# A change to a kernel

A Trainium2 kernel in raw Bass. Each change is traced through the code before it is run; then its result is given, and at the end why.

## The inputs

From the reference program:

~~~python
D_MODEL = 1024
BATCH = 1
SEQ = 256
DEPTH = 2
HEAD_DIM = 64
GLA_WIDTH = D_MODEL // 4
GLA_HEADS = GLA_WIDTH // HEAD_DIM
GLA_GATE_RANK = 16
GLA_GATE_TAU = 16.0
GLA_CHUNK = 16
SSD_WIDTH = D_MODEL // 2
SSD_HEADS = SSD_WIDTH // HEAD_DIM
SSD_GROUPS = 2
SSD_HEADS_PER_GROUP = SSD_HEADS // SSD_GROUPS
SSD_STATE = 64
SSD_CONV = 4
SSD_CHUNK = 64
SSD_XBC = SSD_WIDTH + 2 * SSD_GROUPS * SSD_STATE
RWKV_WIDTH = D_MODEL // 4
RWKV_HEADS = RWKV_WIDTH // HEAD_DIM
RWKV_DECAY_RANK = 64
RWKV_A_RANK = 64
RWKV_GATE_RANK = 128
RWKV_GN_EPS = 64e-5
MIX_WIDTH = GLA_WIDTH + SSD_WIDTH + RWKV_WIDTH
GLA_SPLITS = (GLA_WIDTH, GLA_WIDTH, GLA_WIDTH, GLA_WIDTH, GLA_GATE_RANK)
SSD_SPLITS = (SSD_WIDTH, SSD_XBC, SSD_HEADS)
RWKV_SPLITS = (RWKV_WIDTH, RWKV_WIDTH, RWKV_WIDTH, RWKV_DECAY_RANK, RWKV_A_RANK, RWKV_GATE_RANK)
GLA_COLS = sum(GLA_SPLITS)
SSD_COLS = sum(SSD_SPLITS)
RWKV_COLS = sum(RWKV_SPLITS)
N_IN = GLA_COLS + SSD_COLS + RWKV_COLS
N_EXPERTS = 16
TOP_K = 2
~~~

The reference program's inputs, by name, type and shape:

~~~text
x: float32 [1, 256, 1024]
w_in: float32 [2, 1024, 3352]
gla_w_alpha: float32 [2, 16, 256]
gla_b_alpha: float32 [2, 256]
gla_norm_g: float32 [2, 64]
ssd_conv_w: float32 [2, 4, 768]
ssd_conv_b: float32 [2, 768]
ssd_dt_bias: float32 [2, 8]
ssd_A_log: float32 [2, 8]
ssd_D: float32 [2, 8]
ssd_norm_g: float32 [2, 512]
rwkv_mu: float32 [2, 1024]
rwkv_w0: float32 [2, 256]
rwkv_w2: float32 [2, 64, 256]
rwkv_a0: float32 [2, 256]
rwkv_a2: float32 [2, 64, 256]
rwkv_g2: float32 [2, 128, 256]
rwkv_k_k: float32 [2, 256]
rwkv_k_a: float32 [2, 256]
rwkv_r_k: float32 [2, 4, 64]
rwkv_ln_g: float32 [2, 256]
rwkv_ln_b: float32 [2, 256]
w_out: float32 [2, 1024, 1024]
ln1_g: float32 [2, 1024]
ln1_b: float32 [2, 1024]
router_w: float32 [1024, 16]
router_b: float32 [16]
exp_w_gate: float32 [2, 16, 1024, 512]
exp_w_up: float32 [2, 16, 1024, 512]
exp_w_down: float32 [2, 16, 512, 1024]
ln2_g: float32 [2, 1024]
ln2_b: float32 [2, 1024]
~~~

## The kernel

This version passes the check below. Parts that the changes do not touch are left out, as marked.

~~~python
from contextlib import ExitStack
import concourse.bass as bass
import numpy as np
from concourse import mybir
ALU = mybir.AluOpType
ACT = mybir.ActivationFunctionType
AX = mybir.AxisListType
F32 = mybir.dt.float32
P = 128
HALF = 64
def hybrid_trunk(nc: bass.Bass, t: dict, out: bass.AP):
    L, D, N_IN = t["w_in"].shape
    S = t["x"].shape[1]
    TT = S // P
    KD = D // P
    NE = t["exp_w_gate"].shape[1]
    FF = t["exp_w_gate"].shape[3]
    FB = FF // P
    GW = t["gla_w_alpha"].shape[2]
    RANK = t["gla_w_alpha"].shape[1]
    SW = t["ssd_norm_g"].shape[1]
    SH = t["ssd_D"].shape[1]
    RW = t["rwkv_w0"].shape[1]
    HD = t["gla_norm_g"].shape[1]
    NH = GW // HD
    XBC = t["ssd_conv_w"].shape[2]
    TAPS = t["ssd_conv_w"].shape[1]
    XB = XBC // P
    NG = 4
    EPG = NE // NG
    CH = 64
    NC = S // CH
    ALPHA = float((2 * L) ** 0.25)
    EPS = 1e-5
    GN_EPS = 64e-5
    BCOL = 512
# ... lines 37 to 41 left out
    NSLOT = 4
# ... lines 43 to 61 left out
    index = {(l, name): n for n, (l, name, _) in enumerate(order)}
    landed, seen = [], [0] * NSLOT
# ... lines 64 to 67 left out
    for name, per in (("ssd_conv_w", TAPS * XB), ("ssd_conv_b", XB), ("rwkv_mu", 8), ("rwkv_w0", 2), ("rwkv_a0", 2),
                      ("rwkv_k_k", 2), ("rwkv_k_a", 2), ("rwkv_r_k", 2), ("gla_b_alpha", 2), ("ssd_norm_g", 4),
                      ("gla_norm_g", 1)):
        rows[name] = (n_rows, per)
        n_rows += L * per
    with ExitStack() as ctx:
        def sb(name, shape, dt=F32):
            return ctx.enter_context(nc.sbuf_tensor(name, shape, dt))
        class Signal:
            def __init__(self, name, per=1):
                self.sem, self.per, self.given = ctx.enter_context(nc.semaphore(name)), per, 0
            def __call__(self, l, n=None):
                return self.sem, l * self.per + (self.per if n is None else n)
        class Chain:
            def __init__(self, name):
                self.sem, self.n = ctx.enter_context(nc.semaphore(name)), 0
            def add(self, ins):
                ins.then_inc(self.sem, 1)
                self.n += 1
            def join(self, eng):
                eng.wait_ge(self.sem, self.n)
        bank = [ctx.enter_context(nc.psum_tensor(f"bank{i}", [P, 512], F32)) for i in range(8)]
# ... lines 90 to 96 stand in the diff
        tri_incl = sb("tri_incl", [P, P])
        tri_after = sb("tri_after", [P, P])
        chunk_mask = sb("chunk_mask", [P, 2, P])
        level_mask = sb("level_mask", [P, 6, P])
        level0_tm = sb("level0_tm", [P, P])
        scan_reset = sb("scan_reset", [P, S])
        vec_rows = sb("vec_rows", [P, P])
        vec = sb("vec", [P, n_rows])
        om_mu = sb("om_mu", [P, L * 8])
        om_ka = sb("om_ka", [P, L * 2])
        neg_w0 = sb("neg_w0", [P, L * 2])
        neg_a0 = sb("neg_a0", [P, L * 2])
        lr_w = sb("lr_w", [P, L, RW])
        g2_w = sb("g2_w", [P, L, RW])
        alpha_w = sb("alpha_w", [RANK, L, GW])
# ... lines 112 to 166 stand in the diff
        small_loaded = ctx.enter_context(nc.semaphore("small_loaded"))
        ln_loaded = Signal("ln_loaded", 2 * 32)
        gn_loaded = Signal("gn_loaded", 32)
        stored = ctx.enter_context(nc.semaphore("stored"))
        masks_done = ctx.enter_context(nc.semaphore("masks_done"))
        s_small = ctx.enter_context(nc.semaphore("s_small"))
        rows_zero = ctx.enter_context(nc.semaphore("rows_zero"))
        pool_step = ctx.enter_context(nc.semaphore("pool_step"))
# ... lines 175 to 206 stand in the diff
        def halves(h):
            return slice(HALF * (h % 2), HALF * (h % 2) + HALF), h // 2
        def tile_(j):
            return slice(P * j, P * j + P)
        def each(ap, n):
            return ap.unsqueeze(1).to_broadcast([P, n, ap.shape[-1]])
        def wide(ap, n):
# ... lines 214 to 219 stand in the diff
            return (lvl, inv)[q // 2][:, q % 2]
        def seg_w(q, i):
            return seg_w4(q)[:, i, :]
        def xdt(j):
            return inv_t[:, j].rearrange("p h s -> p (h s)")
        xw = b_cm[:].rearrange("p b s -> p (b s)")
        def gsc4(j):
            return sc[j][:].rearrange("p b s -> p (b s)").rearrange("p (h s) -> p h s", h=NH)
        def gsc(j, h):
            return gsc4(j)[:, h, :]
# ... lines 230 to 232 left out
        def _(sp):
            for j in range(TT):
                sp.dma_start(x_tm[:, j, :], t["x"][0, tile_(j), :]).then_inc(x_loaded, 16)
            sp.wait_ge(rows_zero, 1)
            for name, (at, per) in rows.items():
                src = t[name]
                if name == "gla_norm_g":
                    for h in range(2):
                        sp.dma_start(vec_rows[at:at + L, h * HD:(h + 1) * HD], src).then_inc(rows_loaded, 16)
# ... lines 242 to 248 left out
                sp.dma_start(vec_rows[at:at + L * per, :], flat).then_inc(rows_loaded, 16)
            for n, (l, name, parts) in enumerate(order):
                if n >= NSLOT:
                    sp.wait_ge(*done(*last_use(*order[n - NSLOT][:2])))
                for src, c in parts:
                    rows_n, cols = src.shape[1], src.shape[2]
                    dst = ring[:, n % NSLOT].rearrange("p k n -> p (k n)").rearrange("p (k n) -> p k n", k=rows_n)
                    sp.dma_start(dst[:, :, c:c + cols], src).then_inc(slot_full[n % NSLOT], 16)
            sp.wait_ge(*done("v_x2", L - 1))
            for j in range(TT):
                sp.dma_start(out[0, tile_(j), :], x_tm[:, j, :]).then_inc(stored, 16)
            sp.wait_ge(stored, 16 * TT)
        @block.gpsimd
        def _(pool):
            n = 0
            def step(ins):
                nonlocal n
                ins.then_inc(pool_step, 1)
                n += 1
                pool.wait_ge(pool_step, n)
            def keep(ap, base, pattern, mult, op=ALU.is_ge):
                step(G.affine_select(out=ap, in_=ap, compare_op=op, fill=0.0, base=base, pattern=pattern,
                                     channel_multiplier=mult))
            G.memset(vec_rows[:], 0.0).then_inc(rows_zero, 1)
            small = [(lr_w[0:HALF], t["rwkv_w2"].rearrange("l r c -> r l c")),
                     (lr_w[HALF:P], t["rwkv_a2"].rearrange("l r c -> r l c")),
                     (g2_w[:], t["rwkv_g2"].rearrange("l r c -> r l c")),
                     (alpha_w[:], t["gla_w_alpha"].rearrange("l r c -> r l c")),
                     (rout_w[:], t["router_w"].rearrange("(p k) e -> p k e", k=KD)),
                     (rout_b[:], t["router_b"].partition_broadcast(P))]
            for i, name in enumerate(("ssd_dt_bias", "ssd_A_log", "ssd_D")):
                for l in range(L):
                    small.append((ssd_small[:, i, l, :], t[name][l].partition_broadcast(P)))
# ... lines 282 to 288 stand in the diff
            keep(ident[:], 0, [[1, P]], -1)
            for h in range(2):
                keep(ident2[HALF * h:HALF * h + HALF, :], 0, [[-1, HD]], 1)
                keep(ident2[HALF * h:HALF * h + HALF, :], 0, [[1, HD]], -1)
            halves2 = head_ones[:].rearrange("p (b c) -> p b c", b=2)
            keep(halves2, 0, [[-HALF, 2], [0, HALF]], 1)
# ... lines 295 to 300 stand in the diff
                keep(m, i - 1, [[CH, 2], [1, CH]], -1)
            for j in range(6):
                m, nb = 2 ** j, P // 2 ** (j + 1)
                v = level_mask[:, j, :].rearrange("p (b h i) -> p b h i", h=2, i=m)[:, :, 1, :]
                step(G.memset(v, 1.0))
                keep(v, 0, [[-2 * m, nb], [0, m]], 1)
                keep(v, m - 1, [[2 * m, nb], [0, m]], -1)
            v = level0_tm[:].rearrange("p (b h) -> p b h", h=2)
            step(G.memset(v[:, :, 1], 0.0))
            keep(v[:, :, 0], -1, [[-2, P // 2]], 1)
            keep(v[:, :, 0], 1, [[2, P // 2]], -1)
            step(G.memset(scan_reset[:].rearrange("p (c i) -> p c i", i=CH)[:, :, 0], 0.0))
            for ap, value in ((ln_shift, 15 * float(np.log(2.0))), (eps_ln, EPS), (eps_gn, GN_EPS)):
                step(G.memset(ap[:], value))
            G.memset(unit_gain[:], 1.0).then_inc(masks_done, 1)
            for l in range(L):
                if l:
                    pool.wait_ge(*done("v_x2", l - 1))
                for which in range(2):
                    if which:
                        pool.wait_ge(*done("v_x1", l))
                    for i, name in enumerate(("ln1_g", "ln1_b") if which == 0 else ("ln2_g", "ln2_b")):
                        pool.dma_start(ln_vec[:, i, :], t[name][l].partition_broadcast(P)).then_inc(ln_loaded.sem, 16)
                    if which == 0:
                        for i, name in enumerate(("rwkv_ln_g", "rwkv_ln_b")):
                            pool.dma_start(gn_vec[:, i, :], t[name][l].partition_broadcast(P)) \
                                .then_inc(gn_loaded.sem, 16)
        @block.tensor
        def _(pe):
            def weights(l, name):
                n = index[l, name]
                pe.wait_ge(slot_full[n % NSLOT], landed[n])
                return ring[:, n % NSLOT]
# ... lines 334 to 373 left out
            for l in range(L):
                def proj(i):
                    project(l, i)
                if l == 0:
# ... lines 378 to 381 left out
                    T.transpose(bank[4][:, 0:P], vec_rows[:], ident[:]).then_inc(vec_turned, 1)
                    pe.wait_ge(small_loaded, 16 * (6 + 3 * L))
# ... lines 384 to 582 left out
                for j in range(TT):
                    pe.wait_ge(*done("v_w", l, 2 * j + 2))
                    pe.wait_ge(*done("s_xs", l, j + 1))
# ... lines 586 to 591 left out
                pe.wait_ge(*done("s_xs", l, 3))
                pe.wait_ge(*done("s_edge", l))
# ... lines 594 to 651 left out
                pe.wait_ge(*done("v_cat", l))
                pe.wait_ge(*done("s_cat", l))
                for hf in range(2):
                    w = weights(l, f"out{hf}")
                    for j in range(TT):
                        for b in range(KD):
                            m = T.matmul(bank[4 + 2 * hf + j][:], x_cm[:, b, tile_(j)], w[:, b, :], start=(b == 0),
                                         stop=(b == KD - 1))
                        inc(m, "t_mix")
                pe.wait_ge(*done("v_x1", l))
                for i in range(4):
                    for k in (2 * i, 2 * i + 1):
                        for j in range(TT):
                            m = T.transpose(bank[i][:, (k % 2) * S + P * j:(k % 2) * S + P * j + P],
                                            x_tm[:, j, k::KD], ident[:])
                    inc(m, "t_x1")
                pe.wait_ge(*done("s_x1", l))
                for j in range(TT):
                    for k in range(KD):
# ... lines 671 to 699 stand in the diff
        E_HALF = float(np.exp(-0.5))
        def conv_taps(l, i):
            for b in range(2):
                blk = 2 * (i - 4) + b
                for tap in range(TAPS - 1):
                    s = TAPS - 1 - tap
                    yield (xbc[:, blk, s:], bank[i % 2][:, b * S:b * S + S - s], vcol("ssd_conv_w", l, tap * XB + blk))
        @block.vector
        def _(dve):
            c = Chain("v_chain")
            def do(ins):
                c.add(ins)
                c.join(dve)
            def recip1(ap, plus=True):
                do(V.tensor_scalar(ap, ap, 1.0, None, ALU.add))
                return V.reciprocal(ap, ap)
            dve.wait_ge(vec_turned, 1)
            c.add(V.tensor_copy(vec[:], bank[4][:, 0:n_rows]))
            dve.wait_ge(small_loaded, 16 * (6 + 3 * L))
            c.join(dve)
            for dst, name, sc_, off in ((om_mu, "rwkv_mu", -1.0, 1.0), (om_ka, "rwkv_k_a", -1.0, 1.0),
                                        (neg_w0, "rwkv_w0", -1.0, 0.0), (neg_a0, "rwkv_a0", -1.0, 0.0)):
                at, per = rows[name]
# ... lines 723 to 731 left out
            def anchors(cum, an):
                v = cum.rearrange("p b (c i) -> p b c i", i=CH)
                do(V.tensor_copy(an[:, :, 0, :], v[:, :, :, CH // 2 - 1]))
                do(V.tensor_tensor(an[:, :, 1, :], v[:, :, :, CH - 1], an[:, :, 0, :], ALU.subtract))
                c.add(V.tensor_tensor(an[:, :, 2, 0:NC - 1], an[:, :, 1, 0:NC - 1], an[:, :, 0, 1:NC], ALU.add))
                do(V.tensor_copy(an[:, :, 2, NC - 1:NC], an[:, :, 1, NC - 1:NC]))
            def minus_anchor(out_, cum, an):
                for b in range(2):
                    i = V.tensor_tensor(out_[:, b].rearrange("p (c i) -> p c i", i=CH),
                                        cum[:, b].rearrange("p (c i) -> p c i", i=CH),
                                        wide(an[:, b, 0, :], CH), ALU.subtract)
                    if b == 0:
                        c.add(i)
# ... lines 745 to 757 stand in the diff
                    inc(V.bn_aggr(bn2[:, j, :], bn6[:, j].rearrange("p a b -> p (a b)")), "v_var")
                dve.wait_ge(ln_loaded.sem, 64 * l + 32 * (which + 1))
                for j in range(TT):
                    dve.wait_ge(*done("s_rstd", l, 2 * which + j + 1))
                    do(V.tensor_scalar(x_tm[:, j], x_tm[:, j], bn2[:, j, 0:1], bn2[:, j, 1:2], ALU.subtract, ALU.mult))
                    do(V.tensor_tensor(x_tm[:, j], x_tm[:, j], ln_vec[:, 0], ALU.mult))
                    ins = V.tensor_tensor(x_tm[:, j], x_tm[:, j], ln_vec[:, 1], ALU.add)
                inc(ins, "v_x1" if which == 0 else "v_x2")
            for l in range(L):
# ... lines 767 to 839 left out
                dve.wait_ge(*done("t_proj", l, 8))
# ... lines 841 to 877 left out
                def gla_qk():
                    dve.wait_ge(*done("s_expl", l))
# ... lines 880 to 948 left out
                for j in range(TT):
                    dve.wait_ge(*done("s_xs", l, j + 1))
# ... lines 951 to 957 left out
                dve.wait_ge(*done("s_edge", l))
# ... lines 959 to 961 left out
                dve.wait_ge(*done("t_sssd", l))
# ... lines 963 to 965 left out
                for j in range(TT):
                    dve.wait_ge(*done("t_gsc", l, j + 1))
                    inc(V.tensor_tensor(gsc4(j), bank[(4, 7)[j]][:].rearrange("p (h s) -> p h s", h=NH),
                                        each(chunk_mask[:, 1, :], NH), ALU.mult), "v_gsc")
                dve.wait_ge(*done("t_sgla", l))
# ... lines 971 to 988 left out
                dve.wait_ge(*done("s_gnr", l))
                dve.wait_ge(gn_loaded.sem, 32 * (l + 1))
# ... lines 991 to 1021 left out
                for j in range(TT):
                    dve.wait_ge(*done("s_rssd", l, j + 1))
# ... lines 1024 to 1030 left out
                dve.wait_ge(*done("t_ygla", l))
# ... lines 1032 to 1035 left out
                dve.wait_ge(*done("s_rgla", l))
                do(V.tensor_tensor(yc, yc, wide(rr, HD), ALU.mult))
                for j in range(TT):
                    ins = V.tensor_tensor(heads[:, j, 0:GW], sc[2][:, j], gla_vg[:, j, GW:], ALU.mult)
                    if j == 0:
                        c.add(ins)
                c.join(dve)
                inc(ins, "v_heads")
                for i in (1, 3):
                    dve.wait_ge(*done("t_cat", l, i + 1))
                    for b in range(2):
# ... lines 1047 to 1055 stand in the diff
                score, sel = rt[:, 1], rt[:, 2]
                do(recip1(score))
                do(V.tensor_tensor(sel, score, each(rout_b[:], TT), ALU.add))
                s4 = sel.rearrange("p j (g k) -> p (j g) k", k=EPG)
                pr = rt[:, 3:5].rearrange("p a j e -> p (a j e)")[:, 0:6 * TT * NG].rearrange("p (k m) -> p k m", k=6)
                n = 0
                for a in range(EPG):
                    for b in range(a + 1, EPG):
                        c.add(V.tensor_tensor(pr[:, n, :], s4[:, :, a], s4[:, :, b], ALU.add))
                        n += 1
                c.join(dve)
                gs = rg[:, 0].rearrange("p j g -> p (j g)")
                do(V.tensor_reduce(gs, pr.rearrange("p k m -> p m k"), AX.X, ALU.max))
                beat = rg[:, 1]
# ... lines 1070 to 1079 left out
                do(V.tensor_scalar(beat, beat, 0.5, None, ALU.is_lt))
                rank = rt[:, 3]
                do(V.memset(rank, 0.0))
                r4 = rank.rearrange("p j (g k) -> p (j g) k", k=EPG)
                t4 = rt[:, 4].rearrange("p j (g k) -> p (j g) k", k=EPG)
                for a in range(EPG):
                    if a:
                        do(V.tensor_tensor(t4[:, :, 0:a], s4[:, :, a:a + 1].to_broadcast([P, TT * NG, a]), s4[:, :, 0:a], ALU.is_gt))
                        do(V.tensor_tensor(r4[:, :, 0:a], r4[:, :, 0:a], t4[:, :, 0:a], ALU.add))
                    if a < EPG - 1:
                        do(V.tensor_tensor(t4[:, :, a + 1:], s4[:, :, a:a + 1].to_broadcast([P, TT * NG, EPG - 1 - a]),
# ... lines 1091 to 1122 stand in the diff
        def _(act):
            c = Chain("s_chain")
            def do(ins):
                c.add(ins)
                c.join(act)
            def flat(p):
                return p.rearrange("p b s -> p (b s)")
            def silu_arg(out_, in_, name):
                return inc(A.activation(out_, in_, ACT.Exp, scale=-1.0), name)
            A.preload_act_table_set("natural_log_exp_and_others")
            act.wait_ge(small_loaded, 16 * (6 + 3 * L))
            A.activation(ssd_small[:, 1], ssd_small[:, 1], ACT.Exp).then_inc(s_small, 1)
            for l in range(L):
# ... lines 1136 to 1141 left out
                for i in range(4):
                    act.wait_ge(*done("t_proj", l, i + 1))
                    for b in range(2):
                        k = 2 * i + b
                        ins = A.activation(rwc[:, k, :], bank[i % 2][:, b * S:b * S + S], ACT.Copy,
                                           scale=om_mu[:, l * 8 + k:l * 8 + k + 1])
                    inc(ins, "s_mu")
                def conv(i):
                    act.wait_ge(*done("t_proj", l, i + 1))
                    for b in range(2):
                        blk = 2 * (i - 4) + b
                        ins = A.activation(xbc[:, blk, :], bank[i % 2][:, b * S:b * S + S], ACT.Identity,
                                           scale=vcol("ssd_conv_w", l, (TAPS - 1) * XB + blk), bias=vcol("ssd_conv_b", l, blk))
# ... lines 1155 to 1204 left out
                for i, (name, dst) in enumerate((("s_qk", gla_q), ("s_qk", gla_k))):
                    act.wait_ge(*done("t_proj", l, 9 + i))
# ... lines 1207 to 1221 left out
                def vg(i):
                    act.wait_ge(*done("t_proj", l, 11 + i))
                    inc(A.activation(gla_vg[:, i], bank[i % 2][:], ACT.Copy), "s_vg")
                def zz(i):
                    act.wait_ge(*done("t_proj", l, 13 + i))
# ... lines 1227 to 1251 left out
                act.wait_ge(*done("t_gkt", l))
# ... lines 1253 to 1270 left out
                for i in (0, 2):
                    act.wait_ge(*done("t_cat", l, i + 1))
                    for b in range(2):
                        inc(A.activation(x_cm[:, 2 * i + b, :], bank[i][:, b * S:b * S + S], ACT.Copy,
                                         scale=cat_gain(l, 2 * i + b)), "s_cat")
                def ln_rstd(which):
                    for j in range(TT):
                        act.wait_ge(*done("v_var", l, 2 * which + j + 1))
                        rstd(bn2[:, j, 1:2], bn2[:, j, 1:2], 1, eps_ln, "s_rstd")
                ln_rstd(0)
                for i in range(4):
                    act.wait_ge(*done("t_x1", l, i + 1))
                    inc(A.activation(x_cm[:, 2 * i:2 * i + 2, :], bank[i][:].rearrange("p (k s) -> p k s", k=2),
# ... lines 1284 to 1297 stand in the diff
        "exp_w_up", "exp_w_down", "ln2_g", "ln2_b"]
def kernel(**inputs):
    import numpy as _np
    import concourse.bacc as _bacc
    from concourse import mybir as _mybir
    from concourse.bass_utils import run_bass_kernel_spmd as _run
    nc = _bacc.Bacc("TRN2", target_bir_lowering=False, num_devices=1)
    arrays, aps = {}, {}
    for name in _INS:
# ... lines 1307 to 1309 left out
    shape = inputs["x"].shape
# ... lines 1311 to 1314 left out
~~~

## The check

Each version is built for the chip and then run in the instruction-level simulator with its race detector on. The run must end, and the outputs must be finite and agree with the reference within bounds. A version can fail by a data race, a semaphore race, a deadlock, NaN or inf, wrong values, a read of memory that it has not written, or a refusal by the build. The simulator fills memory that was never written with NaN and refuses most reads of bytes that still belong to an earlier tile.

## Change 1, to the kernel above

~~~diff
--- before.py
+++ after.py
@@ -90,7 +90,6 @@
         ring = sb("ring", [P, NSLOT, KD, BCOL])
         x_tm = sb("x_rows", [P, TT, D])
         x_cm = sb("x_cm", [P, KD, S])
-        heads = sb("heads", [P, TT, D])
         ident = sb("ident", [P, P])
         ident2 = sb("ident2", [P, HD])
         head_ones = sb("head_ones", [P, P])
@@ -112,55 +111,78 @@
         rout_w = sb("rout_w", [P, KD, NE])
         rout_b = sb("rout_b", [P, NE])
         ln_vec = sb("ln_vec", [P, 2, D])
-        gn_vec = sb("gn_vec", [P, 2, RW])
         ssd_small = sb("ssd_small", [P, 3, L, SH])
-        gla_q = sb("gla_q", [P, 2, S])
-        gla_k = sb("gla_k", [P, 2, S])
-        gla_kt = sb("gla_kt", [P, TT, GW])
-        gla_vg = sb("gla_vg", [P, TT, 2 * GW])
-        z_tm = sb("z_rows", [P, TT, SW])
-        xbc = sb("xbc", [P, XB, S])
-        alr = sb("alr", [RANK, S])
-        dt = sb("dt", [P, TT, SH])
-        da = sb("da", [P, TT, SH])
-        dte = sb("dte", [P, 4, SH])
-        big = sb("big", [P, 16 * S])
-        rwc = big[:, 0:8 * S].rearrange("p (b s) -> p b s", b=8)
-        fac = [big[:, (8 + 2 * i) * S:(10 + 2 * i) * S].rearrange("p (b s) -> p b s", b=2) for i in range(4)]
-        gmat = big[:].rearrange("p (t h x y s) -> p t h x y s", t=TT, h=NH, x=2, y=2)
-        sc = [sb(f"sc{i}", [P, 2, S]) for i in range(4)]
-        tmq = sb("tmq", [P, TT, 3, RW])
-        a_w1 = sb("a_w1", [P, TT, NH, 2, HD])
-        b_cm = sb("b_cm", [P, 2, S])
-        k_cm = sb("k_cm", [P, 2, S])
-        ar_cm = sb("ar_cm", [P, 2, 2, S])
-        anchor = sb("anchor", [P, 2, 3, NC])
-        anchor_g = sb("anchor_g", [P, 2, 3, NC])
-        inv = sb("inv", [P, TT, NH, P])
-        inv_t = sb("inv_t", [P, TT, NH, P])
-        lvl = sb("lvl", [P, TT, NH, P])
-        tm_t = sb("tm_t", [P, 2, 2, HD])
-        g_tm = sb("g_rows", [P, TT, RW])
-        st_rw = sb("st_rw", [P, 2, NC, HD])
-        st_gla = sb("st_gla", [P, 2, NC, HD])
-        st_ssd = sb("st_ssd", [P, 4 * HD])
-        bonus = sb("bonus", [P, TT, NH])
-        g_silu = sb("g_silu", [P, TT, GW])
-        b_tm = sb("b_tm", [P, P])
         unit_gain = sb("unit_gain", [P, 1])
         ln_shift = sb("ln_shift", [P, 1])
         eps_ln = sb("eps_ln", [P, 1])
         eps_gn = sb("eps_gn", [P, 1])
-        gn = sb("gn", [P, 2, TT, NH])
-        rms = sb("rms", [P, TT, NH])
         rms_s = sb("rms_s", [P, TT, 2])
         bn6 = sb("bn6", [P, TT, 2, 6])
         bn2 = sb("bn2", [P, TT, 2])
         rt = sb("rt", [P, 6, TT, NE])
         rg = sb("rg", [P, 4, TT, NG])
         gate = sb("gate", [P, TT, NE])
-        he = big[:, 0:FB * S].rearrange("p (b s) -> p b s", b=FB)
-        sil = [big[:, (4 + i) * S:(5 + i) * S] for i in range(4)]
+        tri_before = sb("tri_before", [P, P])
+        all_ones = sb("all_ones", [P, P])
+        slot_row = sb("slot_row", [P, P])
+        pos = sb("pos", [P, TT, NE])
+        crowded = sb("crowded", [P, 1], mybir.dt.int32)
+        mixers = ExitStack()
+        def mx(name, shape):
+            return mixers.enter_context(nc.sbuf_tensor(name, shape, F32))
+        heads = mx("heads", [P, TT, D])
+        gn_vec = mx("gn_vec", [P, 2, RW])
+        gla_q = mx("gla_q", [P, 2, S])
+        gla_k = mx("gla_k", [P, 2, S])
+        gla_kt = mx("gla_kt", [P, TT, GW])
+        gla_vg = mx("gla_vg", [P, TT, 2 * GW])
+        z_tm = mx("z_rows", [P, TT, SW])
+        xbc = mx("xbc", [P, XB, S])
+        alr = mx("alr", [RANK, S])
+        dt = mx("dt", [P, TT, SH])
+        da = mx("da", [P, TT, SH])
+        dte = mx("dte", [P, 4, SH])
+        big = mx("big", [P, 16 * S])
+        rwc = big[:, 0:8 * S].rearrange("p (b s) -> p b s", b=8)
+        fac = [big[:, (8 + 2 * i) * S:(10 + 2 * i) * S].rearrange("p (b s) -> p b s", b=2) for i in range(4)]
+        gmat = big[:].rearrange("p (t h x y s) -> p t h x y s", t=TT, h=NH, x=2, y=2)
+        sc = [mx(f"sc{i}", [P, 2, S]) for i in range(4)]
+        tmq = mx("tmq", [P, TT, 3, RW])
+        a_w1 = mx("a_w1", [P, TT, NH, 2, HD])
+        b_cm = mx("b_cm", [P, 2, S])
+        k_cm = mx("k_cm", [P, 2, S])
+        ar_cm = mx("ar_cm", [P, 2, 2, S])
+        anchor = mx("anchor", [P, 2, 3, NC])
+        anchor_g = mx("anchor_g", [P, 2, 3, NC])
+        inv = mx("inv", [P, TT, NH, P])
+        inv_t = mx("inv_t", [P, TT, NH, P])
+        lvl = mx("lvl", [P, TT, NH, P])
+        tm_t = mx("tm_t", [P, 2, 2, HD])
+        g_tm = mx("g_rows", [P, TT, RW])
+        st_rw = mx("st_rw", [P, 2, NC, HD])
+        st_gla = mx("st_gla", [P, 2, NC, HD])
+        st_ssd = mx("st_ssd", [P, 4 * HD])
+        bonus = mx("bonus", [P, TT, NH])
+        g_silu = mx("g_silu", [P, TT, GW])
+        b_tm = mx("b_tm", [P, P])
+        gn = mx("gn", [P, 2, TT, NH])
+        rms = mx("rms", [P, TT, NH])
+        mixers.close()
+        F32R = mybir.dt.float32r
+        w_hi = [sb(f"w_hi{i}", [P, 4, BCOL], F32R) for i in range(3)]
+        w_lo = [sb(f"w_lo{i}", [P, 4, BCOL], F32R) for i in range(3)]
+        x_hi = sb("x_hi", [P, TT, D], F32R)
+        x_lo = sb("x_lo", [P, TT, D], F32R)
+        xg_hi = sb("xg_hi", [P, KD, P], F32R)
+        xg_lo = sb("xg_lo", [P, KD, P], F32R)
+        y_hi = sb("y_hi", [P, D], F32R)
+        y_lo = sb("y_lo", [P, D], F32R)
+        pick = [sb(f"pick{i}", [P, TT, P], F32R) for i in range(2)]
+        pick_t = sb("pick_t", [P, S], F32R)
+        act_g = sb("act_g", [P, BCOL])
+        he = sb("he", [P, BCOL])
+        he_t = sb("he_t", [P, FB, P])
+        g_slot = sb("g_slot", [P, 1])
         slot_full = [ctx.enter_context(nc.semaphore(f"slot_full{i}")) for i in range(NSLOT)]
         x_loaded = ctx.enter_context(nc.semaphore("x_loaded"))
         rows_loaded = ctx.enter_context(nc.semaphore("rows_loaded"))
@@ -175,32 +197,37 @@
         vec_turned = ctx.enter_context(nc.semaphore("vec_turned"))
         vec_ready = ctx.enter_context(nc.semaphore("vec_ready"))
         SIG = {}
+        STEPS = dict(t_gather=1, t_gslot=1, t_use=4, t_he=1, t_down=1, t_scat=1,
+                     v_pick=1, v_gslot=1, v_wlo=4, v_he=1, v_xglo=1, v_ylo=1,
+                     s_whi=4, s_silu=1, s_xghi=1, s_het=2, s_yhi=1)
         for name, per in dict(
                 t_x=4, t_x1=4, t_proj=14, t_lowrank=4, t_turned=5, t_pair=8, t_ltm=2, t_mv=2, t_lp=10, t_inv=10, t_xa=2,
                 t_q=1, t_carry=1, t_srw=3, t_yrw=1, t_glaz=1, t_ssd_tm=3, t_edge=1, t_cb=1, t_seg=4, t_yssd=3,
-                t_sssd=1, t_gkt=1, t_gsc=2, t_sgla=1, t_ygla=1, t_cat=4, t_mix=4, t_route=1, t_gu=FB * NE, t_down=NE,
+                t_sssd=1, t_gkt=1, t_gsc=2, t_sgla=1, t_ygla=1, t_cat=4, t_mix=4, t_route=1, t_slots=1,
                 v_proj=8, v_gates=2, v_ssmax=1, v_decay=1, v_ratio=1, v_bonus=1, v_kcm=1, v_bcm=1, v_rcm=1,
                 v_pair=8, v_inv0=2, v_lvl=10, v_inv=10, v_q=1, v_carry=1, v_srw=3, v_gz=1, v_gcum=1, v_gqk=1,
                 v_xbc=3, v_dt=1, v_da=1, v_lhs=4, v_w=4, v_xdt=2, v_xw=1, v_sssd=1, v_yssd=2,
                 v_gsc=2, v_sgla=3, v_gnvar=1, v_glasum=1, v_heads=3, v_var=4, v_x1=1, v_logit=1,
- v_he=FB * NE, v_acc=NE, v_x2=1, v_cat=4,
+ v_sel=1, v_flag=1, v_xlo=1, v_x2=1, v_cat=4,
                 s_x=4, s_x1=4, s_route=1, s_mu=4, s_conv=3, s_low=2, s_sq=1, s_ez=1, s_ea=1, s_g=1, s_norm=1, s_e=3, s_turned=5,
                 s_mv=2, s_lp=10, s_xa=2, s_qk=2, s_vg=2, s_z=2, s_gln=1, s_ge=1, s_silx=3, s_dtl=1, s_seg=4,
-                s_edge=1, s_xs=3, s_rssd=2, s_gnr=1, s_rgla=1, s_cat=4, s_rstd=4, s_eg=FB * NE, s_expl=1,
+                s_edge=1, s_xs=3, s_rssd=2, s_gnr=1, s_rgla=1, s_cat=4, s_rstd=4, s_xhi=1, s_expl=1,
                 s_silg=1, s_silz=2).items():
             SIG[name] = Signal(name, per)
+        for name, per in STEPS.items():
+            SIG[name] = Signal(name, per * 2 * NE)
         def done(name, l, n=None):
             assert n is None or 1 <= n <= SIG[name].per
             return SIG[name](l, n)
-        def inc(ins, name):
-            SIG[name].given += 1
-            return ins.then_inc(SIG[name].sem, 1)
+        def inc(ins, name, by=1):
+            SIG[name].given += by
+            return ins.then_inc(SIG[name].sem, by)
         def last_use(l, name):
             kind = name.rstrip("0123456789")
             e = int(name[len(kind):] or 0)
             n = {"rw": 2 * e + 2, "xbc": 2 * e + 6, "qk": 10, "vg": 12, "z": 14, "out": 2 * e + 2,
-                 "gate": (e + 1) * FB, "up": (e + 1) * FB, "down": e + 1}[kind]
-            return {"out": "t_mix", "gate": "t_gu", "up": "t_gu", "down": "t_down"}.get(kind, "t_proj"), l, n
+                 "gate": 8 * e + 6, "up": 8 * e + 8, "down": 2 * e + 2}[kind]
+            return {"out": "t_mix", "gate": "v_wlo", "up": "v_wlo", "down": "t_down"}.get(kind, "t_proj"), l, n
         def vcol(name, l, b):
             at, per = rows[name]
             return vec[:, at + l * per + b:at + l * per + b + 1]
@@ -214,6 +241,187 @@
             return ap.unsqueeze(2).to_broadcast([P, ap.shape[1], n])
         V, A, T, G = nc.vector, nc.scalar, nc.tensor, nc.gpsimd
         block = ctx.enter_context(nc.Block())
+        CROWD = P + 0.5
+        b_gate, b_up, b_y = bank[4], bank[5], (bank[6], bank[7])
+        def two_ways(eng, l, emit):
+            eng.wait_ge(*done("v_flag", l))
+            flag = eng.value_load(crowded[0:1, 0:1], min_val=0, max_val=1)
+            for rounds, value in ((1, 0), (2, 1)):
+                with eng.If(flag == value):
+                    emit(rounds)
+        def experts_t(pe, weights, l, rounds):
+            N = NE * rounds
+            def at(name, n):
+                return done(name, l, n * 2 // rounds)
+            def gather(n):
+                if n:
+                    pe.wait_ge(*at("s_yhi", n))
+                    pe.wait_ge(*at("v_ylo", n))
+                pe.wait_ge(*at("v_pick", n + 1))
+                for k in range(KD):
+                    o = b_y[k // 4][:, (k % 4) * P:(k % 4) * P + P]
+                    for j in range(TT):
+                        for x in (x_hi, x_lo):
+                            m = T.matmul(o, x[:, j, k::KD], pick[n % 2][:, j, :], start=(j == 0 and x is x_hi),
+                                         stop=(j == TT - 1 and x is x_lo))
+                inc(m, "t_gather", 2 // rounds)
+            def scatter(n):
+                pe.wait_ge(*at("s_het", 2 * n + 2))
+                pe.wait_ge(*at("s_yhi", n + 1))
+                pe.wait_ge(*at("v_ylo", n + 1))
+                for j in range(TT):
+                    for hf in range(2):
+                        for y in (y_hi, y_lo):
+                            m = T.matmul(bank[2 * j + hf][:], pick_t[:, tile_(j)], y[:, hf * 512:hf * 512 + 512],
+                                         start=(n == 0 and y is y_hi), stop=(n == N - 1 and y is y_lo))
+                inc(m, "t_scat", 2 // rounds)
+            pe.wait_ge(*done("s_xhi", l))
+            pe.wait_ge(*done("v_xlo", l))
+            gather(0)
+            for n in range(N):
+                e = n // rounds
+                pe.wait_ge(*at("s_het", 2 * n)) if n else None
+                for j in range(TT):
+                    m = T.matmul(b_up[:, 0:1], pick[n % 2][:, j, :].bitcast(F32), gate[:, j, e:e + 1], start=(j == 0),
+                                 stop=(j == TT - 1))
+                inc(m, "t_gslot", 2 // rounds)
+                pe.wait_ge(*at("s_xghi", n + 1))
+                pe.wait_ge(*at("v_xglo", n + 1))
+                for q in range(4):
+                    if q == 2:
+                        pe.wait_ge(*at("v_gslot", n + 1))
+                    pe.wait_ge(*at("s_whi", 4 * n + q + 1))
+                    pe.wait_ge(*at("v_wlo", 4 * n + q + 1))
+                    i = (4 * n + q) % 3
+                    for k in range(4):
+                        kk = 4 * (q % 2) + k
+                        for t3, (x, w) in enumerate(((xg_hi, w_hi[i]), (xg_hi, w_lo[i]), (xg_lo, w_hi[i]))):
+                            m = T.matmul((b_gate, b_up)[q // 2][:], x[:, kk, :], w[:, k, :], start=(kk == 0 and t3 == 0),
+                                         stop=(kk == KD - 1 and t3 == 2))
+                    inc(m, "t_use", 2 // rounds)
+                if n + 1 < N:
+                    gather(n + 1)
+                if n:
+                    scatter(n - 1)
+                pe.wait_ge(*at("v_he", n + 1))
+                for fb in range(FB):
+                    T.transpose(b_gate[:, fb * P:fb * P + P], he[:, fb::FB], ident[:])
+                for j in range(TT):
+                    m = T.transpose(b_up[:, tile_(j)], pick[n % 2][:, j, :].bitcast(F32), ident[:])
+                inc(m, "t_he", 2 // rounds)
+                w = weights(l, f"down{e}").rearrange("p a b -> p (a b)").rearrange("p (b n) -> p b n", b=FB)
+                pe.wait_ge(*at("s_het", 2 * n + 1))
+                if n + 1 < N:
+                    pe.wait_ge(*at("s_xghi", n + 2))
+                    pe.wait_ge(*at("v_xglo", n + 2))
+                for hf in range(2):
+                    for fb in range(FB):
+                        m = T.matmul(b_y[hf][:], he_t[:, fb, :], w[:, fb, hf * 512:hf * 512 + 512], start=(fb == 0),
+                                     stop=(fb == FB - 1))
+                inc(m, "t_down", 2 // rounds)
+            scatter(N - 1)
+        def split_order(N):
+            first = [0, 1, 2]
+            return first, [[4 * n + 3, 4 * n + 4, 4 * n + 5, 4 * n + 6] for n in range(N)]
+        def half_block(l, q, rounds):
+            n, i = divmod(q, 4)
+            b = index[l, f"{'gate' if i < 2 else 'up'}{n // rounds}"]
+            return b, ring[:, b % NSLOT, 4 * (i % 2):4 * (i % 2) + 4, :]
+        def experts_s(act, l, rounds):
+            N = NE * rounds
+            def at(name, n):
+                return done(name, l, n * 2 // rounds)
+            def w_split(q):
+                if q >= 4 * N:
+                    return
+                if q >= 3:
+                    act.wait_ge(*at("t_use", q - 2))
+                b, w = half_block(l, q, rounds)
+                act.wait_ge(slot_full[b % NSLOT], landed[b])
+                inc(A.activation(w_hi[q % 3][:], w, ACT.Copy), "s_whi", 2 // rounds)
+            def x_split(n):
+                act.wait_ge(*at("t_gather", n + 1))
+                for i in range(2):
+                    m = A.activation(xg_hi[:, 4 * i:4 * i + 4], b_y[i][:].rearrange("p (k s) -> p k s", k=4), ACT.Copy)
+                inc(m, "s_xghi", 2 // rounds)
+            first, later = split_order(N)
+            x_split(0)
+            for q in first:
+                w_split(q)
+            for n in range(N):
+                if n:
+                    act.wait_ge(*at("t_down", n))
+                    for i in range(2):
+                        m = A.activation(y_hi[:, i * 512:i * 512 + 512], b_y[i][:], ACT.Copy)
+                    inc(m, "s_yhi", 2 // rounds)
+                for q in later[n][:3]:
+                    w_split(q)
+                act.wait_ge(*at("t_use", 4 * n + 4))
+                inc(A.activation(act_g[:], b_gate[:], ACT.Silu), "s_silu", 2 // rounds)
+                if n + 1 < N:
+                    x_split(n + 1)
+                act.wait_ge(*at("t_he", n + 1))
+                inc(A.activation(he_t[:], b_gate[:].rearrange("p (b s) -> p b s", b=FB), ACT.Copy), "s_het", 2 // rounds)
+                inc(A.activation(pick_t[:], b_up[:, 0:S], ACT.Copy), "s_het", 2 // rounds)
+                w_split(later[n][3])
+            act.wait_ge(*at("t_down", N))
+            for i in range(2):
+                m = A.activation(y_hi[:, i * 512:i * 512 + 512], b_y[i][:], ACT.Copy)
+            inc(m, "s_yhi", 2 // rounds)
+        def experts_v(dve, l, rounds):
+            N = NE * rounds
+            def at(name, n):
+                return done(name, l, n * 2 // rounds)
+            def w_split(q):
+                if q >= 4 * N:
+                    return
+                b, w = half_block(l, q, rounds)
+                dve.wait_ge(*at("s_whi", q + 1))
+                inc(V.tensor_tensor(w_lo[q % 3][:], w, w_hi[q % 3][:].bitcast(F32), ALU.subtract), "v_wlo", 2 // rounds)
+            def x_split(n):
+                dve.wait_ge(*at("s_xghi", n + 1))
+                for i in range(2):
+                    m = V.tensor_tensor(xg_lo[:, 4 * i:4 * i + 4], b_y[i][:].rearrange("p (k s) -> p k s", k=4),
+                                        xg_hi[:, 4 * i:4 * i + 4].bitcast(F32), ALU.subtract)
+                inc(m, "v_xglo", 2 // rounds)
+            def y_split(n):
+                dve.wait_ge(*at("s_yhi", n + 1))
+                for i in range(2):
+                    cs = slice(i * 512, i * 512 + 512)
+                    m = V.tensor_tensor(y_lo[:, cs], b_y[i][:], y_hi[:, cs].bitcast(F32), ALU.subtract)
+                inc(m, "v_ylo", 2 // rounds)
+            def picks(n):
+                if n >= N:
+                    return
+                if n >= 2:
+                    dve.wait_ge(*at("t_he", n - 1))
+                e, r = divmod(n, rounds)
+                for j in range(TT):
+                    m = V.tensor_scalar(pick[n % 2][:, j, :], slot_row[:], float(P * r), pos[:, j, e:e + 1], ALU.add,
+                                        ALU.is_equal)
+                inc(m, "v_pick", 2 // rounds)
+            first, later = split_order(N)
+            picks(0)
+            picks(1)
+            x_split(0)
+            for q in first:
+                w_split(q)
+            for n in range(N):
+                if n:
+                    y_split(n - 1)
+                dve.wait_ge(*at("t_gslot", n + 1))
+                inc(V.tensor_copy(g_slot[:], b_up[:, 0:1]), "v_gslot", 2 // rounds)
+                for q in later[n][:3]:
+                    w_split(q)
+                dve.wait_ge(*at("s_silu", n + 1))
+                dve.wait_ge(*at("v_gslot", n + 1))
+                inc(V.scalar_tensor_tensor(out=he[:], in0=act_g[:], scalar=g_slot[:, 0:1], in1=b_up[:], op0=ALU.mult,
+                                           op1=ALU.mult), "v_he", 2 // rounds)
+                if n + 1 < N:
+                    x_split(n + 1)
+                picks(n + 2)
+                w_split(later[n][3])
+            y_split(N - 1)
         def seg_in(q, i):
             return sc[q][:].rearrange("p b s -> p (b s)")[:, tile_(i)]
         def seg_w4(q):
@@ -282,7 +490,7 @@
             for dst, src in small:
                 pool.dma_start(dst, src).then_inc(small_loaded, 16)
             n_small = len(small)
-            for m in (ident, ident2, head_ones, tri_incl, tri_after, chunk_mask, level_mask, level0_tm, scan_reset):
+            for m in (ident, ident2, head_ones, tri_incl, tri_after, tri_before, all_ones, chunk_mask, level_mask, level0_tm, scan_reset):
                 one = 0.0 if m is level_mask else 1.0
                 step(G.memset(m[:], one))
             keep(ident[:], 0, [[-1, P]], 1)
@@ -295,6 +503,8 @@
             keep(halves2, HALF - 1, [[HALF, 2], [0, HALF]], -1)
             keep(tri_incl[:], 0, [[1, P]], -1)
             keep(tri_after[:], -1, [[-1, P]], 1)
+            keep(tri_before[:], -1, [[1, P]], -1)
+            step(G.iota(slot_row[:], [[1, P]], base=0, channel_multiplier=0, allow_small_or_imprecise_dtypes=True))
             for i in range(2):
                 m = chunk_mask[:, i, :].rearrange("p (b c) -> p b c", b=2)
                 keep(m, 0, [[-CH, 2], [0, CH]], 1)
@@ -671,29 +881,14 @@
                         m = T.matmul(bank[4][:, j * NE:j * NE + NE], x_cm[:, k, tile_(j)], rout_w[:, k, :],
                                      start=(k == 0), stop=(k == KD - 1))
                 inc(m, "t_route")
-                for e in range(NE):
-                    wg, wu = weights(l, f"gate{e}"), weights(l, f"up{e}")
-                    for fb in range(FB):
-                        n = e * FB + fb
-                        if n >= 4:
-                            pe.wait_ge(*done("v_he", l, n - 3))
-                        for i, w in enumerate((wg, wu)):
-                            for k in range(KD):
-                                m = T.matmul(bank[n % 4][:, i * S:i * S + S], w[:, k, fb::FB], x_cm[:, k, :],
-                                             start=(k == 0), stop=(k == KD - 1))
-                        inc(m, "t_gu")
-                    w = weights(l, f"down{e}").rearrange("p a b -> p (a b)").rearrange("p (b n) -> p b n", b=FB)
-                    if e:
-                        pe.wait_ge(*done("v_acc", l, e))
-                    else:
-                        pe.wait_ge(*done("v_logit", l))
-                    pe.wait_ge(*done("v_he", l, (e + 1) * FB))
-                    for j in range(TT):
-                        for hf in range(2):
-                            for fb in range(FB):
-                                m = T.matmul(bank[4 + 2 * j + hf][:], he[:, fb, tile_(j)],
-                                             w[:, fb, hf * 512:hf * 512 + 512], start=(fb == 0), stop=(fb == FB - 1))
-                    inc(m, "t_down")
+                pe.wait_ge(*done("v_sel", l))
+                sel = rt[:, 3]
+                T.matmul(bank[5][:, 0:NE], tri_before[:], sel[:, 0], start=True, stop=True)
+                T.matmul(bank[5][:, NE:2 * NE], tri_before[:], sel[:, 1], start=True, stop=False)
+                T.matmul(bank[5][:, NE:2 * NE], all_ones[:], sel[:, 0], start=False, stop=True)
+                T.matmul(bank[5][:, 2 * NE:3 * NE], all_ones[:], sel[:, 0], start=True, stop=False)
+                inc(T.matmul(bank[5][:, 2 * NE:3 * NE], all_ones[:], sel[:, 1], start=False, stop=True), "t_slots")
+                two_ways(pe, l, lambda rounds: experts_t(pe, weights, l, rounds))
                 if l < L - 1:
                     pe.wait_ge(*done("v_x2", l))
                     turn_x(l + 1)
@@ -745,13 +940,16 @@
                 return i
             def layer_norm(l, which):
                 for j in range(TT):
-                    if which == 0:
-                        for hf in range(2):
+                    for hf in range(2):
+                        if which == 0:
                             dve.wait_ge(*done("t_mix", l, 2 * hf + j + 1))
-                            cs = slice(hf * 512, hf * 512 + 512)
-                            c.add(V.scalar_tensor_tensor(out=x_tm[:, j, cs], in0=x_tm[:, j, cs], scalar=ALPHA,
-                                                         in1=bank[4 + 2 * hf + j][:], op0=ALU.mult, op1=ALU.add))
-                        c.join(dve)
+                        else:
+                            dve.wait_ge(*done("t_scat", l))
+                        cs = slice(hf * 512, hf * 512 + 512)
+                        c.add(V.scalar_tensor_tensor(out=x_tm[:, j, cs], in0=x_tm[:, j, cs], scalar=ALPHA,
+                                                     in1=bank[4 + 2 * hf + j if which == 0 else 2 * j + hf][:],
+                                                     op0=ALU.mult, op1=ALU.add))
+                    c.join(dve)
                     for hf in range(2):
                         c.add(V.bn_stats(bn6[:, j, hf, :], x_tm[:, j, hf * 512:hf * 512 + 512]))
                     c.join(dve)
@@ -1047,9 +1245,6 @@
                         inc(V.tensor_scalar(x_cm[:, 2 * i + b, :], bank[i][:, b * S:b * S + S], cat_gain(l, 2 * i + b),
                                             None, ALU.mult), "v_cat")
                 layer_norm(l, 0)
-                dve.wait_ge(*done("t_x1", l))
-                for j in range(TT):
-                    c.add(V.tensor_scalar(x_tm[:, j], x_tm[:, j], ALPHA, None, ALU.mult))
                 dve.wait_ge(*done("t_route", l))
                 inc(V.tensor_copy(rt[:, 0].rearrange("p j e -> p (j e)"), bank[4][:, 0:TT * NE]), "v_logit")
                 dve.wait_ge(*done("s_route", l))
@@ -1091,32 +1286,21 @@
                                            s4[:, :, a + 1:], ALU.is_ge))
                         do(V.tensor_tensor(r4[:, :, a + 1:], r4[:, :, a + 1:], t4[:, :, a + 1:], ALU.add))
                 do(V.tensor_scalar(rank, rank, 1.5, None, ALU.is_lt))
-                do(V.tensor_tensor(r4, r4, wide(beat.rearrange("p j g -> p (j g)"), EPG), ALU.mult))
+                inc(V.tensor_tensor(r4, r4, wide(beat.rearrange("p j g -> p (j g)"), EPG), ALU.mult), "v_sel")
+                dve.wait_ge(*done("v_sel", l))
                 do(V.tensor_tensor(gate[:], rank, score, ALU.mult))
                 do(V.tensor_reduce(rms_s[:, :, 0], gate[:], AX.X, ALU.add))
                 do(V.reciprocal(rms_s[:, :, 0], rms_s[:, :, 0]))
                 do(V.tensor_tensor(gate[:], gate[:], wide(rms_s[:, :, 0], NE), ALU.mult))
-                for e in range(NE):
-                    for fb in range(FB):
-                        n = e * FB + fb
-                        dve.wait_ge(*done("s_eg", l, n + 1))
-                        s_ = sil[n % 4]
-                        do(recip1(s_))
-                        do(V.tensor_tensor(s_, s_, bank[n % 4][:, 0:S], ALU.mult))
-                        if e:
-                            dve.wait_ge(*done("t_down", l, e))
-                        inc(V.tensor_tensor(he[:, fb, :], s_, bank[n % 4][:, S:2 * S], ALU.mult), "v_he")
-                    dve.wait_ge(*done("t_down", l, e + 1))
-                    for j in range(TT):
-                        for hf in range(2):
-                            o = x_tm[:, j, hf * 512:hf * 512 + 512]
-                            ins = V.scalar_tensor_tensor(out=o, in0=bank[4 + 2 * j + hf][:], scalar=gate[:, j, e:e + 1],
-                                                         in1=o, op0=ALU.mult, op1=ALU.add)
-                            if (j, hf) != (1, 1):
-                                c.add(ins)
-                    c.join(dve)
-                    inc(ins, "v_acc")
-                dve.wait_ge(*done("v_acc", l))
+                dve.wait_ge(*done("s_xhi", l))
+                inc(V.tensor_tensor(x_lo[:], x_tm[:], x_hi[:].bitcast(F32), ALU.subtract), "v_xlo")
+                dve.wait_ge(*done("t_slots", l))
+                do(V.tensor_scalar(pos[:], bank[5][:, 0:TT * NE].rearrange("p (j e) -> p j e", j=TT), 1.0, None, ALU.add))
+                do(V.tensor_tensor(pos[:], pos[:], rank, ALU.mult))
+                do(V.tensor_scalar(pos[:], pos[:], -1.0, None, ALU.add))
+                do(V.tensor_reduce(rms_s[:, 0, 0:1], bank[5][:, 2 * NE:3 * NE], AX.X, ALU.max))
+                inc(V.tensor_scalar(crowded[:], rms_s[:, 0, 0:1], CROWD, None, ALU.is_gt), "v_flag")
+                two_ways(dve, l, lambda rounds: experts_v(dve, l, rounds))
                 layer_norm(l, 1)
         LN2 = float(np.log(2.0))
         @block.scalar
@@ -1284,14 +1468,11 @@
                                      ACT.Copy), "s_x1")
                 act.wait_ge(*done("v_logit", l))
                 inc(A.activation(rt[:, 1], rt[:, 0], ACT.Exp, scale=-1.0), "s_route")
-                for n in range(NE * FB):
-                    act.wait_ge(*done("t_gu", l, n + 1))
-                    if n >= 4:
-                        act.wait_ge(*done("v_he", l, n - 3))
-                    inc(A.activation(sil[n % 4], bank[n % 4][:, 0:S], ACT.Exp, scale=-1.0), "s_eg")
+                inc(A.activation(x_hi[:], x_tm[:], ACT.Copy), "s_xhi")
+                two_ways(act, l, lambda rounds: experts_s(act, l, rounds))
                 ln_rstd(1)
         for name, signal in SIG.items():
-            if signal.given != L * signal.per: print("SIG", name, signal.given, signal.per)
+            assert signal.given == L * signal.per * (2 if name in STEPS else 1), (name, signal.given, signal.per)
 _INS = ["x", "w_in", "gla_w_alpha", "gla_b_alpha", "gla_norm_g", "ssd_conv_w", "ssd_conv_b", "ssd_dt_bias", "ssd_A_log",
         "ssd_D", "ssd_norm_g", "rwkv_mu", "rwkv_w0", "rwkv_w2", "rwkv_a0", "rwkv_a2", "rwkv_g2", "rwkv_k_k", "rwkv_k_a",
         "rwkv_r_k", "rwkv_ln_g", "rwkv_ln_b", "w_out", "ln1_g", "ln1_b", "router_w", "router_b", "exp_w_gate",
~~~

### Trace

1. The hunks in order:
   - `heads` and `gn_vec` leave the fixed SBUF list.
   - The mixer buffers move to a nested `mixers` stack that is closed.
   - `STEPS` signals have size `per * 2 * NE`; `inc` gains `by`; `last_use` is renumbered.
   - `two_ways`, `experts_t`, `experts_s` and `experts_v` are new (banks 0-3 scatter, 4 gate, 5 up, 6-7 gather and down).
   - Pool builds `tri_before`, `all_ones` and `slot_row`.
   - PE's expert loop becomes slot counting in bank 5 plus `two_ways`. `layer_norm(l, 1)` reads banks 0-3 after `t_scat`. DVE's expert loop and Act's loop are replaced, and the final count print becomes an assert.

2. Does SBUF still fit? The mixer set, from `heads` to `rms`, is about 96 KiB; the new set is 24 + 24 + 16 + 8 + 8 + 2 + 1 + 2 + 2 + 2 = about 89 KiB in the same bytes. The fixed set is ring 64, `x_tm` 8, `x_cm` 8, masks and constants about 10, the low-rank weights 6, `ln_vec` 8 and small ones, near 106 KiB. The total is near 202 KiB. The Trainium skill's SBUF page leaves about 208 KiB usable, so the larger of the two sets fits.

3. Do the new signals balance? `t_use` has size 4 * 2 * 16 = 128. With `rounds` 1 there are 64 increments of 2; with `rounds` 2 there are 128 of 1. Both bodies are emitted, so `given` is twice the size, which the assert expects. `at(name, n)` gives 2n or n. `s_het` has size 64, and its largest wait, `2 * n + 2` at n = 15, gives 64, within range.

4. Are ring slots released at the right count? For e = 0, `gate` releases at `v_wlo` 6. With one round, 6 means q = 0, 1, 2 are split, so both gate halves are read. With two rounds, 6 means q = 0 to 5, and the second round's gate halves are q = 4 and 5. `up` at 8 and `down` at `t_down` 2 also cover both cases. The DVE split follows `s_whi` of the same q, so Act's read is covered too.

5. Do the router and slot counts order bank 5? PE waits `v_sel` and writes columns 0-47. The three column ranges are opened and closed one after another, so no open group has its bits cleared. DVE reads after `t_slots` and raises `v_flag`; PE enters `two_ways` on `v_flag`, so its `b_up[:, 0:1]` write comes after DVE's reads. `x_lo` waits `s_xhi`. This part closes.

6. First trip of `experts_t` with `rounds` = 1, l = 0. `gather(0)` skips the `if n` waits, waits `v_pick` 2, writes banks 6 and 7, and gives `t_gather` 2. `picks(0)` and `picks(1)` have no earlier wait, so `v_pick` arrives. `t_gslot` uses bank 5 column 0. Act's `x_split(0)` waits `t_gather` 2 and gives `s_xghi`; DVE gives `v_xglo` after it. Act splits q = 0, 1, 2 with no `t_use` wait, and DVE follows. PE runs q = 0 and q = 1, then waits `v_gslot`; DVE gives it after `t_gslot`. PE runs q = 2.

7. Is w slot reuse safe and live? q = 3 uses slot 0 and waits `at("t_use", 1)`, the use of q = 0. q = 4 waits use count 2 and q = 5 waits count 3, which PE reaches once `v_gslot` is given. Then PE runs q = 3, `t_use` reaches 8 units (count 4), and Act passes `at("t_use", 4)` and runs Silu. `w_lo` writes come after `s_whi`, which itself follows the older use. No cycle appears here.

8. Next PE lines in trip 0: `if n + 1 < N: gather(n + 1)`, hence `gather(1)`. Inside, `if n:` holds with n = 1, and the lines are `pe.wait_ge(*at("s_yhi", n))` and `pe.wait_ge(*at("v_ylo", n))`. These require `s_yhi` >= 2 units, one completed y split. The question is who gives that first `s_yhi`.

9. Act's only `inc(m, "s_yhi", ...)` lines are in its trip n >= 1, after `act.wait_ge(*at("t_down", n))`, and after the loop, after `at("t_down", N)`. The first one therefore sits in trip 1 and needs `t_down` count 1. `t_down` is incremented by PE at the end of its trip 0, after `gather(1)`, the transposes and the down matmuls. PE's queue is held at `gather(1)`, since its waits stand ahead in the same instruction stream.

10. Could Act reach trip 1 another way? In trip 0, after Silu, `if n + 1 < N: x_split(n + 1)` waits `at("t_gather", 2)`. That is given only at the end of `gather(1)`. Act is stuck there, and even beyond it the `t_he` and `t_down` waits need PE. DVE computes `v_he` in trip 0, then `x_split(1)` waits `s_xghi` 2, which Act has not given. `v_ylo` likewise comes from `y_split(0)` in DVE's trip 1.

11. Could an earlier value satisfy the wait? `s_yhi` starts at zero in layer 0, and nothing outside `experts_s` names it. `done` adds l * per = 0. With `rounds` = 2 the wait is for 1 unit and the producer gives 1 at the same place, so the cycle is the same in both branches. Banks 6 and 7 then hold only gather(0)'s result; what gather(1) needs is that Act and DVE finished `xg` of trip 0, which PE had already waited for. The count asked for is one expert later than the stream can supply.

12. Other places, briefly. `scatter(n - 1)` in trip n waits `s_yhi` n, which is produced in Act's trip n after `t_down` n, so that count alone would be attainable. The PSUM banks of `scatter`, 0-3, were last used for `t_x1`, and PE waited `s_x1`. `w_hi` bytes that alias mixer buffers are first written after `t_gather`, past the layer's mixers. `slot_row` is written before `masks_done`; the PE wait on it is in lines left out, and DVE waits `vec_turned`, which PE gives after that wait. None of these is met as an error before trip 0 stops.

13. Weighing: operands printed up to the stop look admissible, with F32R pairs multiplied together and `bitcast(F32)` beside F32 operands. No race was found before the stop. PE waiting in `gather(1)` for `s_yhi`, which needs PE's own later `t_down`, is certain on every schedule in layer 0 and in both branches. The forecast is a deadlock.

Verdict before the run: it deadlocks (chance of passing: 3 in 100).

### Result

The version deadlocked.

~~~text
DeadlockException: Deadlock detected!
simulate(): machine quiescent with 11 timeline(s) still parked — deadlock:
  Core 0: PE waits for ACT, ACT waits for PE.
  The program has branches, so an instruction said to be still to come may never run.
  Core 0: PE is stuck at I-1341 (EventSemaphore, just before kernel.py:265): s_yhi (Sem238) is 0 and must be >= 2. ACT I-17787 (Activation, kernel.py:355) would add 2, but comes 8 instructions after I-17777, where ACT is stuck; 95 more instructions would add to it.
  Core 0: ACT is stuck at I-17777 (Activation, kernel.py:345): t_gather (Sem222) is 2 and must be >= 4. PE I-1373 (Matmult, kernel.py:265) would add 2, but comes 32 instructions after I-1341, where PE is stuck; 94 more instructions would add to it.
  Core 0: PL is stuck at I-425 (DMACopy, kernel.py:533): v_x2 (Sem185) is 0 and must be >= 1. DVE I-15895 (TensorTensor, kernel.py:962) would add 1, but comes 701 instructions after I-14832, where DVE is stuck; 1 more instruction would add to it.
  Core 0: SP is stuck at I-95 (DMACopy, ke
~~~

## Trying a fix

Steps 8 to 10 found this: in `gather(1)` PE needs `s_yhi` (0) >= 2, while ACT needs `t_gather` (2) >= 4 from that gather. Banks 6 and 7 last held down result `n - 2`, so `gather(n)` must wait for split count `n - 1`, from n = 2.

~~~diff
--- before.py
+++ after.py
@@ -255,7 +255,7 @@
                 return done(name, l, n * 2 // rounds)
             def gather(n):
-                if n:
-                    pe.wait_ge(*at("s_yhi", n))
-                    pe.wait_ge(*at("v_ylo", n))
+                if n > 1:
+                    pe.wait_ge(*at("s_yhi", n - 1))
+                    pe.wait_ge(*at("v_ylo", n - 1))
                 pe.wait_ge(*at("v_pick", n + 1))
                 for k in range(KD):
~~~

`gather(1)` now follows the `s_xghi` and `v_xglo` waits alone, and `gather(n + 1)` needs y split count n, which ACT and DVE give early in trip n after `t_down` n. The other waits and the ring releases trace live for both values of `rounds`. The risk is a later fault that the deadlock hid: left-out code that relies on a mixer buffer keeping its contents across layers, or the numbers of the F32R path. Chance of passing: 77 in 100.

The patched version passed the check.

The run bears out the new index: no deadlock, race or wrong value appeared in the simulator, though the patched version was not run on a chip. It does not show which branch of `two_ways` ran. The patch cures the fault and gives up no overlap or part of the change. One word of the forecast is false: `gather(1)` does not follow two waits "alone", since `pe.wait_ge(*at("v_pick", n + 1))` stays. The feared fault in left-out code did not show.

## Why change 1 failed

The rule comes from the code: a wait must not ask for a count whose producer needs a later instruction of the waiting queue. The old loop kept it with `pe.wait_ge(*done("v_acc", l, e))` under `if e`, whose producer needed only earlier instructions of PE, those that give `t_gu` and `t_down` for the experts before `e`. A chip would hang too: engines with their own instruction streams meet only through semaphores, and this count is unreachable on every schedule.

The trace in hindsight. The verdict before the run was right. Steps 8 to 10 decided it, and they hold.

One sentence of step 11 is false as written: `experts_t` and `experts_v` also name `s_yhi`, but only in waits. `experts_s` alone increments it, so the step's conclusion stands.

Step 12 left the PE wait on `masks_done`, which covers `slot_row` for DVE through `vec_turned`, to lines left out. The patched version keeps that code and passed, so the doubt brought no failure there. The pass also bears out step 2 in that the buffers fit in SBUF, though it does not show the total, and it bears out the slot releases of step 4 for the branch that ran. No message shows the two-round branch running, so the claims of steps 4 and 11 for it rest on the code.

To carry over. When a loop is software-pipelined so that the next item's load is issued ahead of the current item's last step, check each wait index against the item whose buffer is really overwritten, and run trip 0 to see whether the producer sits behind the waiting queue.
